# A change to a kernel

A Trainium2 kernel in Tile. Each change is traced through the code before it is run; then its result is given, and at the end why.

## The inputs

From the reference program:

~~~python
D_MODEL = 1024
BATCH = 1
SEQ = 1024
DEPTH = 1
DEC_BATCH = 1
DEC_SEQ = 512
PAST_LEN = 128
GRID_W = 64
N_MEM = 256
EPS = 1e-6
POOL_GROUPS = 4
POOL_GROUP_DIM = D_MODEL // 8
POOL_WIDTH = POOL_GROUPS * POOL_GROUP_DIM
POOL_WINDOWS = (2, 4, 8, 16)
N_HEADS = 8
N_KV_HEADS = 2
HEAD_DIM = 64
ATTN_WIDTH = N_HEADS * HEAD_DIM
KV_WIDTH = N_KV_HEADS * HEAD_DIM
AXIS_DIM = HEAD_DIM // 2
ROPE_THETA = 10000.0
Q_BLOCK = 128
N_X_HEADS = 4
X_HEAD_DIM = D_MODEL // 8
X_WIDTH = N_X_HEADS * X_HEAD_DIM
N_BRANCH = 3
BRANCH_WIDTH = 512
IN_WIDTHS = (POOL_WIDTH, POOL_WIDTH, ATTN_WIDTH, KV_WIDTH, KV_WIDTH, ATTN_WIDTH, X_WIDTH, X_WIDTH, N_BRANCH * D_MODEL)
IN_DIM = 2 * POOL_WIDTH + 2 * ATTN_WIDTH + 2 * KV_WIDTH + 2 * X_WIDTH + N_BRANCH * D_MODEL
kernel_name = "hybrid_pool_gqa_xattn_gated_encoder"
_drawn_inputs = setup_inputs
def setup_inputs(seed: int = 0) -> dict:
    key = jax.random.key(seed)
    ks = jax.random.split(key, 20)
    f32 = jnp.float32
    nrm = lambda k, shape, s: (jax.random.normal(k, shape, f32) * s).astype(f32)
    return {
        "x_prompt": nrm(ks[0], (BATCH, SEQ, D_MODEL), 1.0),
        "x_sample": nrm(ks[1], (DEC_BATCH, DEC_SEQ, D_MODEL), 1.0),
        "mem_prompt": nrm(ks[2], (BATCH, N_MEM, D_MODEL), 1.0),
        "mem_sample": nrm(ks[3], (DEC_BATCH, N_MEM, D_MODEL), 1.0),
        "ln_pre": 1.0 + nrm(ks[4], (D_MODEL,), 0.02),
        "ln_post": 1.0 + nrm(ks[5], (D_MODEL,), 0.02),
        "ln_mem": 1.0 + nrm(ks[6], (D_MODEL,), 0.02),
        "w_in": nrm(ks[7], (D_MODEL, IN_DIM), D_MODEL ** -0.5),
        "b_merge": nrm(ks[8], (N_BRANCH, D_MODEL), 0.01),
        "q_norm": 1.0 + nrm(ks[9], (HEAD_DIM,), 0.02),
        "k_norm": 1.0 + nrm(ks[10], (HEAD_DIM,), 0.02),
        "w_pool": nrm(ks[11], (POOL_GROUPS, POOL_GROUP_DIM, POOL_GROUP_DIM), POOL_GROUP_DIM ** -0.5),
        "pool_scale": 1.0 + nrm(ks[12], (POOL_WIDTH,), 0.1),
        "w_mem_kv": nrm(ks[13], (D_MODEL, 2 * X_WIDTH), D_MODEL ** -0.5),
        "w_branch": nrm(ks[14], (N_BRANCH, BRANCH_WIDTH, D_MODEL), BRANCH_WIDTH ** -0.5),
        "w_out": nrm(ks[15], (D_MODEL, D_MODEL), D_MODEL ** -0.5),
    }
def setup_inputs(seed=0):
    import zlib
    import numpy as np
    out = dict(_drawn_inputs(seed))
    spreads = {}
    factors = {'ln_pre': 2.683,
     'ln_post': 10.634,
     'ln_mem': 8.0,
     'b_merge': 23.477,
     'q_norm': 8.0,
     'k_norm': 8.0}
    for name, (base, spread) in spreads.items():
        noise = np.random.default_rng([zlib.crc32(name.encode()), seed]).standard_normal(out[name].shape)
        drawn = base * np.exp(spread * noise) if base else spread * noise
        out[name] = __import__('jax').numpy.asarray(drawn.astype(out[name].dtype))
    for name, factor in factors.items():
        out[name] = (out[name] * factor).astype(out[name].dtype)
    return out
~~~

## The kernel

This version passes the check below. Parts that the changes do not touch are left out, as marked.

~~~python
from contextlib import ExitStack
from functools import partial
from itertools import islice
import numpy as np
import concourse.bass as bass
import concourse.tile as tile
from concourse import mybir
from concourse._compat import with_exitstack
from concourse.masks import make_identity
F32 = mybir.dt.float32
F32R = mybir.dt.float32r
AF = mybir.ActivationFunctionType
ALU = mybir.AluOpType
AX = mybir.AxisListType
P = 128
D = 1024
KC = D // P
BLK = 512
TT = BLK // P
NH, NG, HD = 8, 2, 64
NXH, XHD, NMEM = 4, 128, 256
WINDOWS = (2, 4, 8, 16)
EPS = 1e-6
PAD = 8
OFF = dict(pool_in=0, pool_gate=512, q=1024, k=1536, v=1664, attn_gate=1792, xq=2304, x_gate=2816, merge=3328)
TILES = {}
def _name(key):
    TILES[key] = len(TILES)
for _f in ("pool_in", "pool_gate", "attn_gate", "xq", "x_gate", "q"):
# ... lines 30 to 50 left out
def encoder_kernel(ctx: ExitStack, tc, wt, xs, xts, mt, cols, rows, rope, edge, ys):
    nc = tc.nc
    v, act, pool, pe = nc.vector, nc.scalar, nc.gpsimd, nc.tensor
    const = ctx.enter_context(tc.tile_pool(name="const", bufs=1))
    sb = ctx.enter_context(tc.tile_pool(name="sb", bufs=1))
    st = ctx.enter_context(tc.tile_pool(name="st", bufs=8))
    ps = ctx.enter_context(tc.tile_pool(name="ps", bufs=1, space=bass.MemoryType.PSUM))
    dr = ctx.enter_context(tc.tile_pool(name="dr", bufs=1, space=bass.MemoryType.DRAM))
    count = [0]
    cost = [0.0]
    def nm(s):
        count[0] += 1
        return f"{s}_{count[0]}"
    def U(dt=F32, n=D):
        return sb.tile([P, D + 2 * PAD], dt, tag="u", bufs=NU, name=nm("u"))[:, :n]
    def M(dt=F32R):
        return sb.tile([P, 2048], dt, tag="med", bufs=NM, name=nm("med"))
    def HU(dt=F32):
        return sb.tile([P, BLK], dt, tag="hu", bufs=NHU, name=nm("hu"))
    def RAW():
        return sb.tile([P, D], F32, tag="raw", bufs=NRAW, name=nm("raw"))
    def A(dt=F32):
        return ps.tile([P, 1024], dt, tag="A", bufs=3, name=nm("A"))
    def B(dt=F32):
        return ps.tile([P, 512], dt, tag="B", bufs=2, name=nm("B"))
    def S(n):
        return st.tile([P, n], F32, tag=f"s{n}", bufs=3 if n == 16 else 8, name=nm("s"))
    def scratch(name, shape):
        return dr.tile(shape, F32, tag=name, bufs=1, name=name)
    def run(g):
        for _ in g:
            pass
    def weave(main, fill):
        owed = 0.0
        for more in main:
            owed += more
            while owed > 0:
                c = cost[0]
                if next(fill, fill) is fill:
                    owed = -1e30
                    break
                owed -= cost[0] - c
    def chain(*gs):
        for g in gs:
            yield from g
    def mm(out, l, r, **k):
        cost[0] += out.free_size() / 2.4
        pe.matmul(out, l, r, **k)
    def tr(out, x, i):
        cost[0] += 107 if i is ident else 56
        pe.transpose(out, x, i[:])
    def mm3(out, l, r, first, last, **k):
        mm(out, l[0], r[0], start=first, stop=False, **k)
        mm(out, l[0], r[1], start=False, stop=False, **k)
        mm(out, l[1], r[0], start=False, stop=last, **k)
    def load(out, src):
        return nc.sync.dma_start(out, src)
    colt = const.tile([P, 44], F32, name="colt")
    hbias = const.tile([P, 24], F32, name="hbias")
    ident = const.tile([P, P], F32, name="ident")
    make_identity(nc, ident)
    identr = const.tile([P, P], F32R, name="identr")
    v.tensor_copy(identr[:], ident[:])
    ones = const.tile([P, P], F32, name="ones")
    v.memset(ones[:], 1.0)
    mhalf = const.tile([P, 16], F32, name="mhalf")
    v.memset(mhalf[:], -0.5)
    ropet = const.tile([P, 2, 8, HD // 2], F32, name="ropet")
    gains = const.tile([P, 2, HD], F32, name="gains")
    edget = const.tile([P, 64], F32, name="edget")
    def late_constants():
        load(ropet[:].rearrange("p s t d -> p (s t d)"), rope)
        load(gains[:].rearrange("p i d -> p (i d)"), rows[0:1, D:D + 128].partition_broadcast(P))
        v.tensor_scalar_mul(gains[:, 0], gains[:, 0], HD ** -0.5)
        load(edget[:], edge)
    def lo_of(out, x, hi):
        v.tensor_tensor(out, x, hi.bitcast(F32), op=ALU.subtract)
    def split(hi, lo, x):
        act.activation(hi, x, AF.Copy)
        lo_of(lo, x, hi)
    def WT():
        return [sb.tile([P, D], F32R, tag=t, bufs=NW, name=nm(t)) for t in ("whi", "wlo")]
    def SUM():
        return sb.tile([P, D], F32, tag="sum", bufs=2, name=nm("sum"))
    def weights(*key, pieces=1):
        raw = RAW()
        load(raw[:], wt[TILES[key]])
        hi, lo = WT()
        with tc.high_priority(AHEAD):
            for i in range(pieces):
                s = slice(i * D // pieces, (i + 1) * D // pieces)
                split(hi[:, s], lo[:, s], raw[:, s])
        return lambda s: (hi[:, s], lo[:, s])
    def rstd_of(ss):
        pool.tensor_scalar(ss, ss, EPS, 1.0, op0=ALU.add, op1=ALU.mult)
        n = ss.free_size()
        for i in range(0, n, 4):
            j = slice(i, min(i + 4, n))
            pool.tensor_tensor(ss[:, j], ss[:, j], mhalf[:, :j.stop - i], op=ALU.pow)
    def mean_squares(sq, out):
        b = B()
        for t in range(TT):
            for i, x in enumerate(sq):
                mm(b[:, 2 * t:2 * t + 2], x[:, t * P:(t + 1) * P], ones[:, :2], start=i == 0, stop=i == len(sq) - 1)
        act.activation(out, b[:, :2 * TT].rearrange("p (t s) -> p t s", s=2)[:, :, 0], AF.Copy)
    def squares(x):
        sq, a = M(F32), HU()
        act.activation(sq[:], x, AF.Square, scale=D ** -0.5)
        v.tensor_tensor(sq[:, :D], sq[:, :D], sq[:, D:], op=ALU.add)
        v.tensor_tensor(a[:], sq[:, :BLK], sq[:, BLK:D], op=ALU.add)
        return a
    def spread(r, out=None):
        dg = U()[:, :BLK]
        shape = [P, TT, P]
        v.tensor_tensor(dg.rearrange("p (t m) -> p t m", t=TT), ident[:].unsqueeze(1).broadcast_to(shape),
                        r.unsqueeze(2).broadcast_to(shape), op=ALU.mult)
        b = B()
        cost[0] += 3 * BLK / 2.4
        mm(b[:], ones[:], dg, start=True, stop=True)
        if out is None:
            return b[:]
        with tc.high_priority(EVAC):
            act.activation(out, b[:], AF.Copy)
    def parts_of(h, c, x):
        t = M()
        tv = t[:].rearrange("p (c s n) -> p c s n", c=2, s=2)
        split(tv[:, :, 0], tv[:, :, 1], x.rearrange("p (c n) -> p c n", c=2))
        for i in range(2):
            h[c + i] = tv[:, i, 0], tv[:, i, 1]
    def long_h(xt, h):
        h += [[None] * 4 for _ in range(7)]
        xv = xt.rearrange("p (k t) -> p k t", k=KC)
        q = [[M(F32) for _ in range(2)] for _ in range(2)]
        for j in range(2):
            for i in range(2):
                load(q[i][j][:].rearrange("p (c n) -> p c n", c=4), xv[:, i * 4:i * 4 + 4, j * BLK:(j + 1) * BLK])
        yield
        r, sp, sq = S(16), [], []
        for j in range(2):
            sq.append([squares(q[i][j][:]) for i in range(2)])
            yield
        for j in range(2):
# ... lines 193 to 195 left out
            yield
            sp.append(HU())
            spread(rj, sp[j][:])
            yield
        b11, b12, b21, b22 = [[q[i][j][:, :D], q[i][j][:, D:]] for i in range(2) for j in range(2)]
        def scaled(i, j):
            for c in range(4):
                x = q[i][j][:, c * BLK:(c + 1) * BLK]
                v.scalar_tensor_tensor(x, x, colt[:, i * 4 + c:i * 4 + c + 1], sp[j][:], op0=ALU.mult, op1=ALU.mult)
        def put(k, x):
            for c in range(2):
                parts_of(h[k], 2 * c, x[c])
        def difference(out, a, b):
            for c in range(2):
                v.tensor_tensor(out[c], a[c], b[c], op=ALU.subtract)
        scaled(0, 0)
        put(0, b11)
        yield
        scaled(1, 0)
        put(1, b21)
        yield
        scaled(0, 1)
        scaled(1, 1)
        yield
        t3, t4 = (U(), U()), (U(), U())
        difference(t3, b22, b12)
        for c in range(2):
            v.tensor_tensor(b11[c], t3[c], b11[c], op=ALU.add)
        put(2, b11)
        difference(b12, b22, b11)
        put(3, b12)
        put(4, t3)
        put(5, b22)
        difference(t4, b21, b11)
        put(6, t4)
    def short_h(xt, h):
        x = [U() for _ in range(4)]
        r, sp = S(16), HU()
        for c in range(4):
            load(x[c], xt[:, c * D:(c + 1) * D])
        yield
        sums = []
        for c in range(2):
            a = RAW()
            act.activation(a[:], x[2 * c], AF.Square, scale=D ** -0.5)
            b = RAW()
            act.activation(b[:], x[2 * c + 1], AF.Square, scale=D ** -0.5)
            v.tensor_tensor(a[:], a[:], b[:], op=ALU.add)
            v.tensor_tensor(a[:, :BLK], a[:, :BLK], a[:, BLK:], op=ALU.add)
            sums.append(a)
        yield
        mean_squares(sums, r[:, :TT])
        rstd_of(r[:, :TT])
        yield
        spread(r[:, :TT], sp[:])
        yield
        for k in range(KC):
            xk = x[k // 2][:, k % 2 * BLK:(k % 2 + 1) * BLK]
            v.scalar_tensor_tensor(xk, xk, colt[:, k:k + 1], sp[:], op0=ALU.mult, op1=ALU.mult)
        h += [None] * KC
        yield
        for c in range(4):
            parts_of(h, 2 * c, x[c])
    def products(pairs, h, n, background, twins=0):
        ops, raw, sums = {}, {}, {}
        steps = [(p, j) for j in range(4) for p in range(twins)] + \
                [(p, j) for p in range(twins, len(pairs)) for j in range(4)]
        def additions(p):
            r0, r1 = raw[p]
            a11, a12, a21, a22 = r0[:, :BLK], r0[:, BLK:], r1[:, :BLK], r1[:, BLK:]
            ta, tb = (SUM(), SUM()) if p != 1 or not twins else (U()[:], U()[:])
            s2, s1, s3, s4 = ta[:, :BLK], ta[:, BLK:], tb[:, :BLK], tb[:, BLK:]
            with tc.high_priority(AHEAD):
                v.tensor_tensor(s1, a21, a22, op=ALU.add)
                v.tensor_tensor(s2, s1, a11, op=ALU.subtract)
                v.tensor_tensor(s3, a11, a21, op=ALU.subtract)
                v.tensor_tensor(s4, a12, s2, op=ALU.subtract)
            sums[p] = ta, tb
        def prepare():
            for p, j in steps:
                if j == 0:
                    raw[p] = RAW(), RAW() if p != 1 or not twins else U()
                    for r, key in zip(raw[p], pairs[p]):
                        load(r[:], wt[TILES[key]])
                if j == (1 if p < twins else 0):
                    additions(p)
                x = (raw[p][0][:], *[t[:] for t in sums[p]], raw[p][1][:, BLK:])[j] if j else raw[p][0][:]
                hi, lo = [w[:, :x.free_size()] for w in WT()]
                with tc.high_priority(AHEAD):
                    split(hi, lo, x)
                for k in range(2 if j < 3 else 1):
                    ops[p, 2 * j + k] = [w[:, k * BLK:(k + 1) * BLK] for w in (hi, lo)]
                yield
        prep = prepare()
        done = 0
        def ready(i):
            nonlocal done
            while done < i and next(prep, prep) is not prep:
                done += 1
        banks = [{} for _ in pairs]
        kept = {}
        def keep(k, b):
            kept[k] = HU()
            with tc.high_priority(EVAC):
                act.activation(kept[k][:, :n], b, AF.Copy)
        for at, (p, j) in enumerate(steps):
            take = pairs[p][2]
            def both(i, j, b, k):
                take(i, j, b, kept.pop((p, k))[:, :n])
            ready(at + LOOK)
            for i in (2 * j, 2 * j + 1)[:2 if j < 3 else 1]:
                bank = "XYXZXZX"[i]
                start = bank not in banks[p]
                if start:
                    banks[p][bank] = (A() if bank == "X" else B())[:, :n]
                b = banks[p][bank]
                w = ops.pop((p, i))
                for c in range(4):
                    s = slice(c * P, (c + 1) * P)
                    mm3(b, (w[0][:, s], w[1][:, s]), h[i][c], start and c == 0, c == 3,
                        skip_group_check=True)
                    if c == 1:
                        yield
# ... lines 319 to 328 left out
                elif i == 5:
                    both(0, 1, b, "p16")
                else:
                    take(1, 0, b, None)
                next(background, None)
                yield
    def plain(pairs, h, background, bank):
        for k0, k1, take in pairs:
            for i, key in enumerate((k0, k1)):
                w, b = weights(*key), bank(i)
                for k in range(KC):
                    mm3(b[:], w(slice(k * P, (k + 1) * P)), h[k], k == 0, k == KC - 1)
                    if k == 3:
                        next(background, None)
                        yield
                take(i, 0, b[:], None)
                next(background, None)
                yield
    def single(i):
        return B()
    def either(i):
        return (A() if i % 2 else B())[:, :BLK]
    def summed(b, s, out=None):
        if s is None and out is None:
            return b
        out = s if out is None else out
        with tc.high_priority(EVAC):
            if s is None:
                act.activation(out, b, AF.Copy)
            else:
                v.tensor_tensor(out, b, s, op=ALU.add)
        return out
    def group(g):
        T = xs[g].shape[0]
# ... lines 363 to 369 left out
        if T == 1024:
            kt = [[sb.tile([P, 1024], F32R, tag="kt", bufs=4, name=nm("kt")) for _ in range(2)] for _ in range(NG)]
            vt = sb.tile([P, 8, NG, 2, HD], F32R, tag="vt", bufs=1, name=nm("vt"))
        else:
            kt = [sb.tile([P, D], F32R, tag="sum", bufs=2, name=nm("kt")) for _ in range(NG)]
            kt = [[t[:, s * BLK:(s + 1) * BLK] for s in range(2)] for t in kt]
            vt = M()[:, :D].rearrange("p (t g s d) -> p t g s d", t=TT, g=NG, s=2)
        tasks = []
        def background():
            while True:
                for t in tasks[:2 if T == 512 else 1]:
                    if next(t, t) is t:
                        tasks.remove(t)
                yield
        def two_wide(dt=F32, n=D):
            if T == 1024:
                return [U(dt, n) for _ in range(2)]
            t = M(dt)
            return [t[:, :D], t[:, D:]]
        def wide(n=D):
            return U(n=n) if T == 1024 else M(F32)[:, :n]
        def to_scratch(field, c0):
            def take(i, j, b, s):
                x = summed(b, s, HU()[:, :n] if s is None else None)
                nc.sync.dma_start(sc[field][c0 + i][:, j * n:(j + 1) * n], x)
            return take
        def silu_of(x, out):
            with tc.high_priority(EVAC):
                t = HU()[:, :n]
                act.activation(t, x, AF.Tanh, scale=0.5)
                v.scalar_tensor_tensor(out, t, 1.0, x, op0=ALU.add, op1=ALU.mult)
        def silu_to_scratch(field, c0):
            def take(i, j, b, s):
                x = summed(b, s)
                o = HU()[:, :n]
                silu_of(x, o)
                nc.sync.dma_start(sc[field][c0 + i][:, j * n:(j + 1) * n], o)
            return take
        def gate_to_scratch(m, c0):
            def take(i, j, b, s):
                x = summed(b, s)
                o = HU()[:, :n] if s is None else s
                with tc.high_priority(EVAC):
                    act.activation(o, x, AF.Tanh, scale=0.5, bias=hbias[:, m * 8 + c0 + i:m * 8 + c0 + i + 1])
                nc.sync.dma_start(sc["merge"][m][c0 + i][:, j * n:(j + 1) * n], o)
            return take
        def room(got, k, n=D):
            if k not in got:
                while len(tasks) > (0 if T == 1024 else 2):
                    next(bg)
                got[k] = two_wide(n=n)
            return got[k]
        def kv_taker():
            got = {}
            def take(i, j, b, s):
                summed(b, s, room(got, 0)[i][:, j * n:(j + 1) * n])
                if (i, j) == (1, 0):
                    tasks.extend(kv_tail(got[0], bb, kt, vt, wide, two_wide) for bb in range(nb))
            return take
        def q_taker(qp):
            got = {}
            def take(i, j, b, s):
                summed(b, s, room(got, 0)[i][:, j * n:(j + 1) * n])
                if (i, j) == (1, 0):
                    tasks.extend(q_tail(got[0], qp, bb, sc["q"], two_wide) for bb in range(nb))
            return take
        def pool_takers(pp):
            got = {}
            def take_in(i, j, b, s):
                summed(b, s, room(got, 0, D + 2 * PAD)[i][:, PAD + j * n:PAD + (j + 1) * n])
            def take_gate(i, j, b, s):
                silu_of(summed(b, s), room(got, 1)[i][:, j * n:(j + 1) * n])
                if (i, j) == (1, 0):
                    tasks.extend(pool_tail(pp * 2 + c, got[0][c], got[1][c], T, sc["br0"], wide, two_wide) for c in range(2))
            return take_in, take_gate
        def two(f, take):
            return [((f, c), (f, c + 1), take(f, c)) for c in (0, 2)]
        def pooled(c):
            a, b = pool_takers(c // 2)
            return [(("pool_in", c), ("pool_in", c + 1), a), (("pool_gate", c), ("pool_gate", c + 1), b)]
# ... lines 450 to 456 left out
        bg = background()
        def drained(g):
            yield from g
            while tasks:
                next(bg)
                yield
# ... lines 463 to 537 left out
        raw, w = HU(), HU(F32R)
# ... lines 539 to 570 left out
    def mem_phase(mkd, mvd, others):
        raw, mh, ml = [M(F32) for _ in range(2)], [], []
# ... lines 573 to 579 left out
        for i in range(4):
            x = raw[i // 2][:, i % 2 * D:(i % 2 + 1) * D]
            hi, lo = sb.tile([P, 1024], F32R, tag="kt", bufs=4, name=nm("mh")), U(F32R)
# ... lines 583 to 594 left out
        def keys(c):
            w = ws.pop(0) if ws else weights("mk", c)
            for k in range(KC):
                mm3(b[c], w(slice(k * P, (k + 1) * P)), m[k], k == 0, k == KC - 1)
        def evacuate(c):
            t, hi, lo = HU(), HU(F32R), HU(F32R)
            with tc.high_priority(EVAC):
                v.tensor_tensor(t[:], b[c], sp[:], op=ALU.mult)
                split(hi[:], lo[:], t[:])
            for g in range(2):
                for s, x in enumerate((hi, lo)):
                    o = s * D + c * NMEM
                    nc.sync.dma_start(mkd[g][:, o:o + NMEM], x[:, g * NMEM:(g + 1) * NMEM].bitcast(F32))
# ... lines 608 to 627 left out
        for kk in range(4):
            w = weights("mv", kk)
            for i in range(2):
                k = kk * 2 + i
                for t in range(TT):
                    ts = slice(t * P, (t + 1) * P)
                    mm3(b[t], (m[k][0][:, ts], m[k][1][:, ts]), w(slice(i * 512, (i + 1) * 512)), k == 0, k == KC - 1)
            next(others, None)
            yield
        for t in range(TT):
            hi, lo = HU(F32R), HU(F32R)
            with tc.high_priority(EVAC):
                act.activation(hi[:], b[t], AF.Copy, scale=r[:, t:t + 1])
                v.scalar_tensor_tensor(lo[:], b[t], r[:, t:t + 1], hi[:].bitcast(F32), op0=ALU.mult, op1=ALU.subtract)
            for s, x in enumerate((hi, lo)):
                o = s * D + t % 2 * BLK
                nc.sync.dma_start(mvd[t // 2][:, o:o + BLK], x[:].bitcast(F32))
    def split_pair(x):
        t = M()
        tv = t[:].rearrange("p (c s n) -> p c s n", c=2, s=2)
        xv = x.rearrange("p (c n) -> p c n", c=2)
        split(tv[:, :, 0], tv[:, :, 1], xv)
        return [(tv[:, c, 0], tv[:, c, 1]) for c in range(2)]
    def from_scratch(field, bs, dt=F32):
        t = M(F32)
        for c in range(4):
            load(t[:, c * BLK:(c + 1) * BLK], field[c][:, bs])
        return t
    def attention(b, sc, kt, vt):
        bs = slice(b * BLK, (b + 1) * BLK)
        qd, gd, out = sc["q"], sc["attn_gate"], sc["br1"]
        nch = KC
        units = [(jp, hd, j) for jp in range(TT // 2) for hd in range(NH) for j in range(2)]
        state = {}
        def ahead(i):
            jp, hd, j = units[i]
            for k, x in ((3, 0), (1, 1)):
                if i == 0 or (i + k) % (2 * NH) == 0 and i + k < len(units):
                    at = 0 if i == 0 else jp + 1
                    if x == 0:
                        state["q", at] = M()
                    load(state["q", at][:, x * D:(x + 1) * D].bitcast(F32), qd[b * TT + at * 2 + x][:])
        def scores(i):
            jp, hd, j = units[i]
            g = hd // (NH // NG)
            q = state["q", jp][:, j * D + hd * P:j * D + (hd + 1) * P]
            a = A()
            for n in range(2):
                ns = slice(n * 512, n * 512 + 512)
                mm(a[:, ns], q, kt[g][0][:, ns], start=True, stop=False)
                mm(a[:, ns], q, kt[g][1][:, ns], start=False, stop=True)
            mx, sm, rc = S(1), S(1), S(1)
            with tc.high_priority(PMAX):
                v.reduce_max(mx[:], a[:], axis=AX.X, negate=True)
                p = U()
                act.activation(p, a[:], AF.Exp, bias=mx[:], accum_out=sm[:])
            v.reciprocal(rc[:], sm[:])
            pool.tensor_scalar(p, p, rc[:], 1.0, op0=ALU.mult, op1=ALU.mult)
            state[i] = p
        def turn(i):
            jp, hd, j = units[i]
            p = state.pop(i)
            if j == 0:
                state["pt", i // 2] = M()[:], M()[:]
            pv = [t.rearrange("p (c j n) -> p c j n", c=nch, j=2) for t in state["pt", i // 2]]
            tp = A()
            for c in range(nch):
                tr(tp[:, c * P:(c + 1) * P], p[:, c * P:(c + 1) * P], ident)
            tv = tp[:].rearrange("p (c n) -> p c n", c=nch)
            with tc.high_priority(PTURN):
                split(pv[0][:, :, j], pv[1][:, :, j], tv)
        def values(i):
            jp, hd, j = units[i]
            g = hd // (NH // NG)
            if j == 0:
                state["o"] = B()
            o, pts = state["o"], state["pt", i // 2]
            for c in range(j * nch // 2, (j + 1) * nch // 2):
                for s in range(2):
                    mm(o[:, :256], vt[:, c, g].rearrange("p s d -> p (s d)"), pts[s][:, c * 256:(c + 1) * 256],
                       start=(c == 0 and s == 0), stop=(c == nch - 1 and s == 1))
            if j == 0:
                return
            del state["pt", i // 2]
            gated(state, jp, hd, o, gd, out, b)
        return [(ahead, scores, turn, values, i, 2560) for i in range(len(units))]
    def pairs_of(sc, kt, vt):
        qd, gd, out = sc["q"], sc["attn_gate"], sc["br1"]
        units = [(jp, hd) for jp in range(TT // 2) for hd in range(NH)]
        state = {}
        def ahead(i):
            jp, hd = units[i]
            for k, x in ((2, 0), (1, 1)):
                if i == 0 or (i + k) % NH == 0 and i + k < len(units):
                    at = 0 if i == 0 else jp + 1
                    if x == 0:
                        state["q", at] = M()
                    load(state["q", at][:, x * D:(x + 1) * D].bitcast(F32), qd[at * 2 + x][:])
        def scores(i):
            jp, hd = units[i]
            g = hd // (NH // NG)
            a, p = A(), U()
            mx, sm, rc = S(2), S(2), S(2)
            for j in range(2):
                q, ns = state["q", jp][:, j * D + hd * P:j * D + (hd + 1) * P], slice(j * BLK, (j + 1) * BLK)
                mm(a[:, ns], q, kt[g][0], start=True, stop=False)
                mm(a[:, ns], q, kt[g][1], start=False, stop=True)
            with tc.high_priority(PMAX):
                v.reduce_max(mx[:], a[:].rearrange("p (j n) -> p j n", j=2), axis=AX.X, negate=True)
                for j in range(2):
                    ns = slice(j * BLK, (j + 1) * BLK)
                    act.activation(p[:, ns], a[:, ns], AF.Exp, bias=mx[:, j:j + 1], accum_out=sm[:, j:j + 1])
            v.reciprocal(rc[:], sm[:])
            for j in range(2):
                ns = slice(j * BLK, (j + 1) * BLK)
                pool.tensor_scalar(p[:, ns], p[:, ns], rc[:, j:j + 1], 1.0, op0=ALU.mult, op1=ALU.mult)
            state[i] = p
        def turn(i):
            p, tp, pt = state[i], A(), M()
            for c in range(4):
                for j in range(2):
                    tr(tp[:, c * 256 + j * P:c * 256 + (j + 1) * P], p[:, j * BLK + c * P:j * BLK + (c + 1) * P], ident)
            with tc.high_priority(PTURN):
                split(pt[:, :D], pt[:, D:], tp[:])
            state[i] = pt
        def values(i):
            jp, hd = units[i]
            o, pt = B(), state.pop(i)
            for c in range(4):
                for s in range(2):
                    mm(o[:, :256], vt[:, c, hd // (NH // NG)].rearrange("p s d -> p (s d)"),
                       pt[:, s * D + c * 256:s * D + (c + 1) * 256], start=(c == 0 and s == 0), stop=(c == 3 and s == 1))
            gated(state, jp, hd, o, gd, out, 0)
        return [(ahead, scores, turn, values, i, 2560) for i in range(len(units))]
    def gated(state, jp, hd, o, gd, out, b):
        r = slice((hd % 2) * 64, (hd % 2) * 64 + 64)
        c, cs = hd // 2, slice(b * BLK + jp * 256, b * BLK + jp * 256 + 256)
        if hd % 2 == 0:
            state["ot"] = HU(), HU()
            load(state["ot"][1][:, :256], gd[c][:, cs])
        ot, gt = state["ot"]
        with tc.high_priority(EVAC):
            act.activation(ot[r, :256], o[64:128, :256], AF.Copy)
            v.tensor_tensor(ot[r, :256], o[0:64, :256], ot[r, :256], op=ALU.add)
        if hd % 2:
            pool.tensor_tensor(ot[:, :256], ot[:, :256], gt[:, :256], op=ALU.mult)
            finished.append((out[c][:, cs], ot[:, :256]))
    finished = []
    def stream(units):
        n = len(units)
        for i in range(-2, n + LAG + VLAG):
            more = units[min(max(i, 0), n - 1)][5] * SHARE / 3 * (1 + (i >= n))
            late = finished[:]
            finished.clear()
            for k, lag in enumerate((-2, 0, LAG, LAG + VLAG)):
                if 0 <= i - lag < n:
                    units[i - lag][k](units[i - lag][4])
                if k > 0 and i >= 0:
                    yield more
            for out, x in late:
                nc.sync.dma_start(out, x)
        for out, x in finished:
            nc.sync.dma_start(out, x)
    def cross(b, sc, mkd, mvd):
        bs = slice(b * BLK, (b + 1) * BLK)
        xqd, gd, out = sc["xq"], sc["x_gate"], sc["br2"]
        state = {}
        def ahead(c):
            xf, xq = HU(), U(F32R)
            load(xf[:], xqd[c][:, bs])
            qh, ql = xq[:, 0:BLK], xq[:, BLK:2 * BLK]
            act.activation(qh, xf[:], AF.Copy, scale=XHD ** -0.5)
            v.scalar_tensor_tensor(ql, xf[:], XHD ** -0.5, qh.bitcast(F32), op0=ALU.mult, op1=ALU.subtract)
            if c in (0, 2):
                k, src = ("mk", mkd) if c == 0 else ("mv", mvd)
                t = M()
                load(t[:].bitcast(F32), src[:])
                state[k] = [t[:, i * D:(i + 1) * D] for i in range(2)]
            state["q", c] = qh, ql
        def scores(c):
            mk = state["mk"]
            qh, ql = state.pop(("q", c))
            a = A()
            ms_ = slice(c * NMEM, (c + 1) * NMEM)
            for t in range(TT):
                ts = slice(t * P, (t + 1) * P)
                mm3(a[:, t * 256:(t + 1) * 256], (qh[:, ts], ql[:, ts]), (mk[0][:, ms_], mk[1][:, ms_]), True, True)
            mx, sm, rc = S(4), S(4), S(4)
            v.reduce_max(mx[:], a[:].rearrange("p (t n) -> p t n", t=TT), axis=AX.X, negate=True)
            p = U()
            for t in range(TT):
                ns = slice(t * 256, t * 256 + 256)
                act.activation(p[:, ns], a[:, ns], AF.Exp, bias=mx[:, t:t + 1], accum_out=sm[:, t:t + 1])
            v.reciprocal(rc[:], sm[:])
            for t in range(TT):
                ns = slice(t * 256, t * 256 + 256)
                pool.tensor_scalar(p[:, ns], p[:, ns], rc[:, t:t + 1], 1.0, op0=ALU.mult, op1=ALU.mult)
            state[c] = p
        def turn(c):
            p = state[c]
            tp = A()
            for m in range(2):
                for t in range(TT):
                    tr(tp[:, m * 512 + t * P:m * 512 + (t + 1) * P], p[:, t * 256 + m * P:t * 256 + (m + 1) * P], ident)
            pt = M()
            split(pt[:, 0:1024], pt[:, 1024:2048], tp[:])
            state[c] = pt
        def values(c):
            pt, mv = state.pop(c), state["mv"]
            o = B()
            for m in range(2):
                s = slice(m * 512 + c * XHD, m * 512 + (c + 1) * XHD)
                mm3(o[:], (mv[0][:, s], mv[1][:, s]), (pt[:, m * 512:(m + 1) * 512], pt[:, 1024 + m * 512:1024 + (m + 1) * 512]), m == 0, m == 1)
            g = HU()
            load(g[:], gd[c][:, bs])
            with tc.high_priority(EVAC):
                v.tensor_tensor(g[:], o[:], g[:], op=ALU.mult)
            finished.append((out[c][:, bs], g[:]))
        return [(ahead, scores, turn, values, c, 3410) for c in range(NXH)]
    def branches(b, sc, merged):
        bs = slice(b * BLK, (b + 1) * BLK)
        raw, gates, acc = {}, {}, []
        order = (0, 2, 1)
        steps = [(n, d) for n in order for d in range(KC)]
        def chunk(n, c):
            if c == 0:
                raw[n] = M(F32)
            load(raw[n][:, c * BLK:(c + 1) * BLK], sc[f"br{n}"][c][:, bs])
        def gate(i):
            if i < len(steps):
                gates[i] = HU()
                load(gates[i][:], sc["merge"][steps[i][0]][steps[i][1]][:, bs])
        def rest():
            for i, (n, d) in enumerate(steps):
                if d == 0:
                    t = raw.pop(n)
                    br = split_pair(t[:, :D]) + split_pair(t[:, D:])
                gate(i + 2)
                if d >= 4 and n != order[-1]:
                    chunk(order[order.index(n) + 1], d - 4)
                yield from merge(n, d, gates.pop(i), br, acc, merged if n == order[-1] else None)
        return [partial(chunk, order[0], c) for c in range(4)] + [partial(gate, i) for i in range(2)], rest()
    def led(g, total, first):
        for i, x in enumerate(g):
            if 0 <= i - total + len(first) < len(first):
                first[i - total + len(first)]()
            yield x
    def block(g, b, sc, last, merged=None):
        bs = slice(b * BLK, (b + 1) * BLK)
        if merged is None:
            merged = []
            first, rest = branches(b, sc, merged)
            for f in first:
                f()
            yield from rest
        yield from out_phase(merged, xs[g][bs, :], ys[g][bs, :], last)
    def merge(n, d, sg, br, acc, merged):
        if not acc:
            acc += [M(F32), M(F32)]
        if d % 2 == 0:
            held[:] = [weights("branch", n, d // 2)]
        w, pj = held[0], either(d) if bare else B()
        for k in range(4):
            mm3(pj[:], w(slice((d % 2) * 512 + k * P, (d % 2) * 512 + (k + 1) * P)), br[k], k == 0, k == 3)
        yield
        at = acc[d // 4][:, (d % 4) * BLK:(d % 4 + 1) * BLK]
        with tc.high_priority(EVAC):
            o = at if n == 0 else sg[:]
            v.scalar_tensor_tensor(o, sg[:], 1.0, pj[:], op0=ALU.add, op1=ALU.mult)
        if n > 0:
            pool.tensor_tensor(at, at, sg[:], op=ALU.add)
        if merged is not None and d % 2:
            merged.extend(split_pair(acc[d // 4][:, (d % 4 - 1) * BLK:(d % 4 + 1) * BLK]))
        yield
    held = []
    def out_phase(merged, src, dst, last):
# ... lines 904 to 906 left out
        lnpost = U()
        load(lnpost, rows[0:1, 0:D].partition_broadcast(P))
        v.tensor_scalar_mul(lnpost, lnpost, 0.25)
        def finish(i):
            ss = S(2)
            v.reduce_sum(ss[:], ssq[:, 2 * i:2 * i + 2, :2], axis=AX.X)
            rstd_of(ss[:])
            with tc.high_priority(-LATER):
                for j in range(2):
                    t = 2 * i + j
                    x = U()
                    load(x, src[t * P:(t + 1) * P, :])
                    v.scalar_tensor_tensor(x, yv[i][:, j], ss[:, j:j + 1], x, op0=ALU.mult, op1=ALU.add)
                    nc.sync.dma_start(dst[t * P:(t + 1) * P, :], x)
        def evacuate(t, n, src, q):
            junk = HU()
            with tc.high_priority(EVAC):
                v.tensor_tensor(yv[t // 2][:, t % 2, n], src, lnpost[:, n], op=ALU.mult)
                act.activation(junk[:, :src.free_size()], src, AF.Square, scale=0.25 * D ** -0.5, accum_out=ssq[:, t, q:q + 1])
        for half in range(1 if last else 2):
            o = [B(), B()] if half else [a[:, i * BLK:(i + 1) * BLK] for a in (A(),) for i in range(2)]
            o += [a[:, i * BLK:(i + 1) * BLK] for a in (A(),) for i in range(2)]
            n = slice(half * BLK, half * BLK + BLK)
# ... lines 930 to 941 left out
        if last:
            av = A()[:].rearrange("p (t n) -> p t n", t=TT)
            for c in range(2):
                w = weights("out", 0, c)
                for kk in range(4):
                    k, s = c * 4 + kk, slice(kk * 256, kk * 256 + 256)
                    for t in range(TT):
                        ts = slice(t * P, (t + 1) * P)
                        mm3(av[:, t], (merged[k][0][:, ts], merged[k][1][:, ts]), w(s),
                            k == 0 and t % 2 == 0, k == KC - 1 and t % 2 == 1)
                    yield
            for t in range(TT):
# ... lines 954 to 958 left out
    def ending(merged, src, dst, yv, ssq, lnpost):
# ... lines 960 to 962 left out
        v.reduce_sum(part[:], ssq[:, :, :2], axis=AX.X)
        pool.tensor_scalar(part[:], part[:], EPS, 1.0, op0=ALU.add, op1=ALU.mult)
        for t in range(TT):
            x = U()
            load(x, src[t * P:(t + 1) * P, :])
            o = either(t)[:, :256]
            for k in range(KC):
# ... lines 970 to 973 left out
            y, ss, junk = yv[t // 2][:, t % 2], S(1), HU()
            act.activation(junk[:, :256], o, AF.Square, scale=0.25 * D ** -0.5, accum_out=ss[:])
            v.tensor_tensor(y[:, cs], o, lnpost[:, cs], op=ALU.mult)
            pool.tensor_scalar(ss[:], ss[:], part[:, t:t + 1], 1.0, op0=ALU.add, op1=ALU.mult)
            pool.tensor_tensor(ss[:], ss[:], mhalf[:, :1], op=ALU.pow)
            for n in (slice(0, 512), slice(512, D)):
                v.scalar_tensor_tensor(x[:, n], y[:, n], ss[:], x[:, n], op0=ALU.mult, op1=ALU.add)
                nc.sync.dma_start(dst[t * P:(t + 1) * P, n], x[:, n])
    act.activation(mhalf[:, :1], mhalf[:, 1:2], AF.Copy)
    mkd, mvd = [[scratch(f"{n}_{g}", [P, 2 * D]) for g in range(2)] for n in ("mk", "mv")]
    h, hs = [], []
    ops = long_h(xts[1], h)
    run(mem_phase(mkd, mvd, ops))
    run(ops)
    v.tensor_scalar_mul(hbias[:], colt[:, 16:40], 0.5)
    late_constants()
    sc, kt, vt, pairs, bg, tasks, drained = group(1)
    pre = short_h(xts[0], hs)
    run(products(pairs[:-4], h, BLK, bg, 2))
    tasks.append(islice(pre, 5))
    run(drained(products(pairs[-4:], h, BLK, bg)))
    run(pre)
    scs, kts, vts, pairs, bg, _, drained = group(0)
    run(plain(pairs[0], hs, bg, either))
    merged = []
    fill = drained(plain(pairs[1], hs, bg, single))
    units = [u for b in range(2) for u in attention(b, sc, kt, vt)]
    units += [u for b in range(2) for u in cross(b, sc, mkd[1], mvd[1])]
    units += pairs_of(scs, kts, vts) + cross(0, scs, mkd[0], mvd[0])
    bare = False
    first, rest = branches(0, sc, merged)
    fill = chain(led(fill, len(pairs[1]) * 4, first), rest)
    weave(stream(units), fill)
    bare = True
    run(fill)
    run(block(1, 0, sc, False, merged))
    run(block(1, 1, sc, False))
    run(block(0, 0, scs, True))
LAG, VLAG, SHARE, LOOK, WAIT = 2, 2, 0.66, 1, 6
AHEAD, EVAC, PMAX, PTURN, LATER = 120, 200, 150, 150, 200
NU, NM, NHU, NRAW, NW = 7, 14, 8, 3, 2
def _pack(w_in, w_mem_kv, w_branch, w_out, w_pool):
    perm = np.concatenate([np.arange(0, HD, 2), np.arange(1, HD, 2)])
    def heads(off, n):
        return np.concatenate([off + h * HD + perm for h in range(n)])
    def fm(w, off):
        return w[:, off:off + P].reshape(KC, P, P).transpose(1, 0, 2).reshape(P, D)
    def rowsof(w, k0, nk):
        return w[k0 * P:(k0 + nk) * P].reshape(nk, P, -1).transpose(1, 0, 2).reshape(P, -1)
    wt = np.zeros((len(TILES), P, D), np.float32)
    for key, i in TILES.items():
        f = key[0]
        if f in ("pool_in", "pool_gate", "attn_gate", "xq", "x_gate", "v"):
            wt[i] = fm(w_in, OFF[f] + key[1] * P)
        elif f == "merge":
            wt[i] = fm(w_in, OFF[f] + key[1] * D + key[2] * P)
        elif f == "q":
            wt[i] = fm(w_in[:, heads(OFF["q"], NH)], key[1] * P)
        elif f == "k":
            wt[i] = fm(w_in[:, heads(OFF["k"], NG)], 0)
        elif f == "branch":
            n, dp = key[1], key[2]
            w = w_branch[n][:, dp * 256:(dp + 1) * 256].reshape(4, P, 2, P)
            wt[i] = w.transpose(1, 2, 0, 3).reshape(P, D)
        elif f == "out":
            wt[i] = rowsof(w_out[:, 512 + key[1] * 256:768 + key[1] * 256], key[2] * 4, 4)
        elif f == "half":
            wt[i] = rowsof(w_out[:, key[1] * 512:(key[1] + 1) * 512], key[2] * 2, 2)
        elif f == "mk":
            wt[i] = fm(w_mem_kv, key[1] * P)
        elif f == "mv":
            wt[i] = rowsof(w_mem_kv[:, 512:], key[1] * 2, 2)
        elif f == "pool":
            wt[i, :, :512] = w_pool.transpose(1, 0, 2).reshape(P, 512)
    return wt, perm
def kernel(**inputs):
    import concourse.bacc as _bacc
    import concourse.tile as _tile
    from concourse.bass_utils import run_bass_kernel_spmd as _run
    a = {k: np.asarray(x) for k, x in inputs.items()}
    wt, perm = _pack(a["w_in"], a["w_mem_kv"], a["w_branch"], a["w_out"], a["w_pool"])
    cols = np.concatenate([a["ln_pre"].reshape(8, P).T, a["ln_mem"].reshape(8, P).T, a["b_merge"].reshape(24, P).T,
                           a["pool_scale"].reshape(4, P).T], axis=1)
    rows = np.concatenate([a["ln_post"], a["q_norm"][perm], a["k_norm"][perm]])[None]
    f = np.float32
    t = np.arange(1024)
    inv = f(10000.0) ** (-np.arange(0, 32, 2, dtype=f) / f(32))
    ang = np.concatenate([(t // 64).astype(f)[:, None] * inv, (t % 64).astype(f)[:, None] * inv], axis=-1)
    c, s = np.cos(ang), np.sin(ang)
    rope = np.stack([c, s]).reshape(2, 8, P, HD // 2).transpose(2, 0, 1, 3).reshape(P, 512)
    edge = np.ones((4, 2, 8), f)
    for g, w in enumerate(WINDOWS):
        for i in range(w // 2):
            edge[g, 0, i] = f(w) / f(i + w // 2)
# ... lines 1068 to 1070 left out
    def turned(x):
        n = x.shape[0]
        return x.T.reshape(8, P, n).transpose(1, 0, 2).reshape(P, 8 * n)
    ins = {"wt": wt, "xt_sample": turned(a["x_sample"][0]), "xt_prompt": turned(a["x_prompt"][0]),
           "mt": np.concatenate([a[k][0].T.reshape(8, P, 256).transpose(1, 0, 2) for k in ("mem_sample", "mem_prompt")], axis=2).reshape(P, 4096),
           "x_sample": a["x_sample"][0], "x_prompt": a["x_prompt"][0],
# ... lines 1077 to 1079 left out
    h = {k: nc.dram_tensor(k, x.shape, mybir.dt.from_np(x.dtype), kind="ExternalInput").ap() for k, x in ins.items()}
    y = {k: nc.dram_tensor(k, (n, D), F32, kind="ExternalOutput").ap() for k, n in (("y_sample", 512), ("y_prompt", 1024))}
# ... lines 1082 to 1088 left out
~~~

## The check

Each version is built for the chip and then run in the instruction-level simulator with its race detector on. The run must end, and the outputs must be finite and agree with the reference within bounds. A version can fail by a data race, a semaphore race, a deadlock, NaN or inf, wrong values, a read of memory that it has not written, or a refusal by the build. The simulator fills memory that was never written with NaN and refuses most reads of bytes that still belong to an earlier tile. Tile gives a tile its slot at its first write; tiles of one tag take their slots in the order in which the code first writes them, while other ready work may be reordered; a deadlock over slots is found when the kernel is built. The race detector takes semaphore waits and drains, with what follows from them, as order. Queue order serves between TensorE's matmuls and transposes, except in the row-tile case below; on another engine it does not order a compute instruction's write after an earlier compute instruction's read, whatever the distance. It also counts as data races, when nothing orders them, two engines on one PSUM bank and 32-partition quadrant, reads included; two matmuls from different row tiles of one tiling mode into one bank and quadrant; and two Pool instructions in which different Q7 cores both read or both write the same 16 partitions, the cores being counted from each operand's start partition. A wait on an engine's compute instruction covers its earlier compute instructions. Most reads of SBUF or PSUM bytes last written under another tensor's name are refused, padding included.

## Change 1, to the kernel above

~~~diff
--- before.py
+++ after.py
@@ -217,17 +217,17 @@
         scaled(0, 1)
         scaled(1, 1)
         yield
-        t3, t4 = (U(), U()), (U(), U())
-        difference(t3, b22, b12)
+        difference(b12, b22, b12)
         for c in range(2):
-            v.tensor_tensor(b11[c], t3[c], b11[c], op=ALU.add)
+            v.tensor_tensor(b11[c], b12[c], b11[c], op=ALU.add)
         put(2, b11)
-        difference(b12, b22, b11)
-        put(3, b12)
-        put(4, t3)
+        t = U(), U()
+        difference(t, b22, b11)
+        put(3, t)
+        put(4, b12)
         put(5, b22)
-        difference(t4, b21, b11)
-        put(6, t4)
+        difference(b21, b21, b11)
+        put(6, b21)
     def short_h(xt, h):
         x = [U() for _ in range(4)]
         r, sp = S(16), HU()
@@ -256,14 +256,15 @@
         yield
         for c in range(4):
             parts_of(h, 2 * c, x[c])
-    def products(pairs, h, n, background, twins=0):
+    def products(pairs, h, n, background, early=False):
         ops, raw, sums = {}, {}, {}
-        steps = [(p, j) for j in range(4) for p in range(twins)] + \
-                [(p, j) for p in range(twins, len(pairs)) for j in range(4)]
+        steps = [(p, j) for p in range(len(pairs)) for j in range(4)]
+        if early:
+            steps.insert(1, steps.pop(4))
         def additions(p):
             r0, r1 = raw[p]
             a11, a12, a21, a22 = r0[:, :BLK], r0[:, BLK:], r1[:, :BLK], r1[:, BLK:]
-            ta, tb = (SUM(), SUM()) if p != 1 or not twins else (U()[:], U()[:])
+            ta, tb = SUM(), SUM()
             s2, s1, s3, s4 = ta[:, :BLK], ta[:, BLK:], tb[:, :BLK], tb[:, BLK:]
             with tc.high_priority(AHEAD):
                 v.tensor_tensor(s1, a21, a22, op=ALU.add)
@@ -274,10 +275,11 @@
         def prepare():
             for p, j in steps:
                 if j == 0:
-                    raw[p] = RAW(), RAW() if p != 1 or not twins else U()
-                    for r, key in zip(raw[p], pairs[p]):
-                        load(r[:], wt[TILES[key]])
-                if j == (1 if p < twins else 0):
+                    raw[p] = [RAW()]
+                    load(raw[p][0][:], wt[TILES[pairs[p][0]]])
+                if j == (early and p < 2):
+                    raw[p].append(RAW())
+                    load(raw[p][1][:], wt[TILES[pairs[p][1]]])
                     additions(p)
                 x = (raw[p][0][:], *[t[:] for t in sums[p]], raw[p][1][:, BLK:])[j] if j else raw[p][0][:]
                 hi, lo = [w[:, :x.free_size()] for w in WT()]
@@ -684,16 +686,20 @@
             v.reciprocal(rc[:], sm[:])
             pool.tensor_scalar(p, p, rc[:], 1.0, op0=ALU.mult, op1=ALU.mult)
             state[i] = p
+        def hand(i):
+            p = state[i]
+            state[i] = U(F32R)
+            act.dma_start(state[i].bitcast(F32), p)
         def turn(i):
             jp, hd, j = units[i]
             p = state.pop(i)
             if j == 0:
                 state["pt", i // 2] = M()[:], M()[:]
             pv = [t.rearrange("p (c j n) -> p c j n", c=nch, j=2) for t in state["pt", i // 2]]
-            tp = A()
+            tp = A(F32R)
             for c in range(nch):
-                tr(tp[:, c * P:(c + 1) * P], p[:, c * P:(c + 1) * P], ident)
-            tv = tp[:].rearrange("p (c n) -> p c n", c=nch)
+                tr(tp[:, c * P:(c + 1) * P], p[:, c * P:(c + 1) * P], identr)
+            tv = tp[:].bitcast(F32).rearrange("p (c n) -> p c n", c=nch)
             with tc.high_priority(PTURN):
                 split(pv[0][:, :, j], pv[1][:, :, j], tv)
         def values(i):
@@ -710,7 +716,7 @@
                 return
             del state["pt", i // 2]
             gated(state, jp, hd, o, gd, out, b)
-        return [(ahead, scores, turn, values, i, 2560) for i in range(len(units))]
+        return [(ahead, scores, turn, values, hand, i, 2560) for i in range(len(units))]
     def pairs_of(sc, kt, vt):
         qd, gd, out = sc["q"], sc["attn_gate"], sc["br1"]
         units = [(jp, hd) for jp in range(TT // 2) for hd in range(NH)]
@@ -758,7 +764,7 @@
                     mm(o[:, :256], vt[:, c, hd // (NH // NG)].rearrange("p s d -> p (s d)"),
                        pt[:, s * D + c * 256:s * D + (c + 1) * 256], start=(c == 0 and s == 0), stop=(c == 3 and s == 1))
             gated(state, jp, hd, o, gd, out, 0)
-        return [(ahead, scores, turn, values, i, 2560) for i in range(len(units))]
+        return [(ahead, scores, turn, values, None, i, 2560) for i in range(len(units))]
     def gated(state, jp, hd, o, gd, out, b):
         r = slice((hd % 2) * 64, (hd % 2) * 64 + 64)
         c, cs = hd // 2, slice(b * BLK + jp * 256, b * BLK + jp * 256 + 256)
@@ -776,13 +782,13 @@
     def stream(units):
         n = len(units)
         for i in range(-2, n + LAG + VLAG):
-            more = units[min(max(i, 0), n - 1)][5] * SHARE / 3 * (1 + (i >= n))
+            more = units[min(max(i, 0), n - 1)][6] * SHARE / 3 * (1 + (i >= n))
             late = finished[:]
             finished.clear()
-            for k, lag in enumerate((-2, 0, LAG, LAG + VLAG)):
-                if 0 <= i - lag < n:
-                    units[i - lag][k](units[i - lag][4])
-                if k > 0 and i >= 0:
+            for k, lag in enumerate((-2, 0, LAG, LAG + VLAG, 1)):
+                if 0 <= i - lag < n and units[i - lag][k]:
+                    units[i - lag][k](units[i - lag][5])
+                if 0 < k < 4 and i >= 0:
                     yield more
             for out, x in late:
                 nc.sync.dma_start(out, x)
@@ -843,7 +849,7 @@
             with tc.high_priority(EVAC):
                 v.tensor_tensor(g[:], o[:], g[:], op=ALU.mult)
             finished.append((out[c][:, bs], g[:]))
-        return [(ahead, scores, turn, values, c, 3410) for c in range(NXH)]
+        return [(ahead, scores, turn, values, None, c, 3410) for c in range(NXH)]
     def branches(b, sc, merged):
         bs = slice(b * BLK, (b + 1) * BLK)
         raw, gates, acc = {}, {}, []
@@ -989,7 +995,7 @@
     late_constants()
     sc, kt, vt, pairs, bg, tasks, drained = group(1)
     pre = short_h(xts[0], hs)
-    run(products(pairs[:-4], h, BLK, bg, 2))
+    run(products(pairs[:-4], h, BLK, bg, True))
     tasks.append(islice(pre, 5))
     run(drained(products(pairs[-4:], h, BLK, bg)))
     run(pre)
@@ -1009,7 +1015,7 @@
     run(block(1, 0, sc, False, merged))
     run(block(1, 1, sc, False))
     run(block(0, 0, scs, True))
-LAG, VLAG, SHARE, LOOK, WAIT = 2, 2, 0.66, 1, 6
+LAG, VLAG, SHARE, LOOK, WAIT = 3, 2, 0.66, 1, 6
 AHEAD, EVAC, PMAX, PTURN, LATER = 120, 200, 150, 150, 200
 NU, NM, NHU, NRAW, NW = 7, 14, 8, 3, 2
 def _pack(w_in, w_mem_kv, w_branch, w_out, w_pool):
~~~

### Trace

1. Hunks in order.
 - `long_h`: `t3` and `t4` (four `U` tiles) go. `b12` and `b21` are overwritten in place, and one pair `t` of `U` is new. Tags "med" and "u".
 - `products`: `twins` becomes `early`. This changes step order, the time of the second `RAW`, and `additions`, which now always uses `SUM`.
 - `attention`: a new `hand` copies `p` by DMA into a `U(F32R)`. `turn` transposes with `identr` into `A(F32R)`.
 - Unit tuples gain a fifth function; `stream` indexes 5 and 6 and adds lag 1.
 - The call passes `True`, and `LAG` goes from 2 to 3.

2. Arithmetic in `long_h`. Old: t3 = b22-b12; b11 += t3; h3 from b22-b11; h4 from t3; h6 from b21-b11. New: `difference(b12, b22, b12)`, then b11 = b12+b11, t = b22-b11, h4 from b12, and b21 = b21-b11 in place. The old b12 has no reader after its overwrite. The old b21 was read by `put(1, b21)`, and Tile tracks that write after read. Elementwise in-place use has identical source and destination patterns. The values agree with the old ones.

3. Slots of tag "med" in `long_h`. `NM` is 14. The `q` tiles take four: b11 = q[0][0], b12 = q[0][1], b21 = q[1][0], b22 = q[1][1], each [P, 2048], with both halves of a block in one tile. Each `put` calls `parts_of` twice, and each `parts_of` does `t = M()`. Seven puts therefore make 14 parts. Does everything fit while the `q` tiles drain?

4. Old order by hand. Puts 0 to 4 take 10 parts, and 10 + 4 = 14 is full. Part 11 (put 5, c=0) takes b12's slot, whose last reader is put 3. Part 12 needs another. `difference(t4, b21, b11)` writes only `U`, needs no "med" slot, and may run ahead; it frees both b11 and b21. Parts 12 and 13 take those. Part 14 takes b22's slot, freed after put 5. All 14 fit exactly, because the last put reads `t4` in tag "u". This count agrees with the passing kernel.

5. New order by hand.
 - Puts 0, 1, 2: parts 1 to 6, with four `q` tiles: 10 slots.
 - `put(3, t)`: parts 7, 8, giving 12.
 - `put(4, b12)`: parts 9, 10, giving 14, full. b12 then has no later reader and is freed.
 - `put(5, b22)`, c=0: part 11 takes b12's slot.
 - c=1: part 12 needs one. `difference(b21, b21, b11)` allocates nothing and can run ahead, so b11 is freed and part 12 takes it. After that split b22 is freed.
 - `put(6, b21)`, c=0: part 13 takes b22's slot. Now 13 parts plus b21 fill 14.
 - c=1: part 14 must be first written by `act.activation(hi, x, AF.Copy)`, whose `x` is `b21[1]`, the second half of q[1][0].
 The only remaining `q` slot is the one being read. It is freed only after this split, and the split cannot begin without a slot.

6. Can one of the 13 parts be released first? Each is kept in `h` and read by `mm3(b, ..., h[i][c], ...)` for every pair, including `pairs[-4:]`. For part 1 to be freed, the last pair's product 0 must run. Pair 0's product 6 reads `h[6][2]` and `h[6][3]`, which live in part 14. Its operands sit in "whi"/"wlo" tiles with `NW` = 2, first written in code order. Later pairs' weights cannot get their slots until those of pair 0's j=3 are read. Its bank X also stays open until i=6, and "A" has three slots. So no part is released ahead of part 14.

7. Do other "med" holders alter this? `squares` uses a temporary `M(F32)`, and `mem_phase` a `raw` pair; both are written earlier in the code and can drain. They could only add occupants. Lines 193 to 195 are left out, but they sit between `squares` and `spread` and cannot free b21. `mh` uses tag "kt" and `U`. The shortage of one slot is independent of schedule: 14 parts + q[1][0] = 15 against 14.

8. `products` with `early`. `steps.insert(1, steps.pop(4))` gives (0,0),(1,0),(0,1),(0,2),(0,3),(1,1). `j == (early and p < 2)` gives j==1 for p 0 and 1, otherwise j==0 (False equals 0). `raw[p][1]` is first read at j=3 and in `additions`, both after the append. RAW takes 0a, 1a, 0b; 1b arrives at (1,1), after `additions(0)` and the splits of 0a let that slot go. The `SUM` pair for p=1 waits on splits of (0,1),(0,2), which precede it. Evacuation lines 319 to 328 are partly left out. Nothing in the printed part closes a cycle.

9. `hand`. In trip i, scores(i) runs, turn(i-3), values(i-5), then hand(i-1). So unit 0 is handed in trip 1 and turned in trip 3. `turn` reads the new tile, wholly written by the DMA under its own name. Source `p` is F32 and the destination is bitcast to F32, so there is no cast, and the ACT queue issues HWDGE. Live `U` tiles are about p(i), p(i-1) and three copies: 5 of 7.

10. Transpose operands: `p` F32R, `identr` F32R, output F32R in PSUM, read as F32. The Trainium skill says a transpose writes the input dtype uncast. It does not say whether unrounded bits fed as float32r survive; this is an open doubt that is met only later.

11. `stream` tuples: all three kinds have seven entries, `None` is skipped by `and units[i - lag][k]`, index 5 is the argument and 6 the cost. `0 < k < 4` preserves three yields per trip. It closes.

12. Weighing: step 5 is certain on every schedule, and the slot cycle is found when the kernel is built, before any data moves. The float32r transpose is only a possibility behind it. The forecast is that the build's scheduling stops at the first write of the fourteenth `parts_of` tile in `long_h`, with no "med" slot ever to be released.

Verdict before the run: it deadlocks (chance of passing: 4 in 100).

### Result

The version deadlocked.

~~~text
DeadlockException: Deadlock detected!
Tile med_93_536 (needed by I-537, InstActivation from kernel.py::129) is waiting for a slot of tag 'med' of pool 'sb' (bufs=14); all of that tag's slots are held by med_19_137, med_67_383, med_68_386, med_74_425, med_75_428, med_82_503, med_83_506, med_86_513, med_87_516, med_88_519, med_89_522, med_90_525, med_91_528, med_92_533.
Tile whi_158_954 (needed by I-956, InstActivation from kernel.py::129) is waiting for a slot of tag 'whi' of pool 'sb' (bufs=2); all of that tag's slots are held by whi_134_803, whi_151_925.
Tile raw_183_1130 (needed by I-1131, InstDMACopy from kernel.py::107) is waiting for a slot of tag 'raw' of pool 'sb' (bufs=3); all of that tag's slots are held by raw_154_944, raw_155_946, raw_182_1128.
If the tiles on a line above must be live at the same time, raise bufs= for their tag or give some of them another tag.
  line 1088, in kernel: with _tile.TileContext(nc) as tc:
~~~

## Trying a fix

Step 5 found this. med_93_536 is the fourteenth part, first written by I-537; med_19_137 is `b21`'s tile, which `put(6, b21)` still reads. The other thirteen holders, med_67_383 to med_92_533, are parts. The whi and raw lines likely follow from the missing `h[6]`.

~~~diff
--- before.py
+++ after.py
@@ -227,6 +227,7 @@
         put(4, b12)
         put(5, b22)
-        difference(b21, b21, b11)
-        put(6, b21)
+        t = U(), U()
+        difference(t, b21, b11)
+        put(6, t)
     def short_h(xt, h):
         x = [U() for _ in range(4)]
~~~

The last difference now goes to two "u" tiles, so `b11` and `b21` are free before part 13; with `b12` and `b22` they supply the four slots that fourteen parts need. `long_h` uses four late `U` tiles in all, as the passing kernel did. What remains open lies behind this fault: the float32r transpose of unrounded `p` may lose bits, and `hand` adds "u" tiles, which fit within seven by count. Chance of passing: 70 in 100.

The patched version passed the check.

The run confirms that the fault was the last source's tag; the patched version was not run on a chip. The patch cures the fault for the check and orders nothing extra. It gives up the in-place result in `b21` for two more `U` tiles. Making `put(3, t)` the last put would by count keep that result in place: its source is in tag "u". That order was not tried.

## Why change 1 failed

By the check's text a tile takes its slot at its first write, and a deadlock over slots is found when the kernel is built. A source in "med" cannot be released before its own last `parts_of` tile has a slot. Before the change `t4`, in tag "u", was the last source, so all four `q` slots were free by then.

On a chip. The build stops while the instructions are being ordered, so no program exists and nothing reaches a chip.

The trace in hindsight. Step 5 decided it, and it holds. One detail in step 6 is false: "Later pairs' weights cannot get their slots until those of pair 0's j=3 are read". By the order in step 8, (1,0) precedes (0,3), and with `NW` = 2 the tiles of (1,1), (1,2) and (1,3) can take the second slot in turn, since products 2 to 5 do not read part 14. Product 6 of (1,3) does, so (0,3) and (1,3) keep both slots and (2,0) is the first step blocked. The conclusion survives. Step 10's float32r transpose stands unchanged in the patched version, which passed, so its values are within the check's bounds in the simulator. Steps 7 and 8 touched left-out lines without resting the verdict on them.

To carry over. When a temporary is replaced by an in-place result, recount the slots of the tag now holding the source while its last copy into that same tag is made. A source in that tag that cannot be released until its last reader has a slot adds one to the count at that moment.
